# A change to a kernel

A Trainium2 kernel in raw Bass. Each change is traced through the code before it is run; then its result is given, and at the end why.

## The inputs

From the reference program:

~~~python
D_MODEL = 1024
BATCH = 1
SEQ = 512
DEPTH = 2
D_FF = 4 * D_MODEL
NORM_EPS = 1e-6
N_EVEN = (DEPTH + 1) // 2
N_ODD = DEPTH // 2
GDN_HEADS = 8
GDN_HEAD_DIM = 64
GDN_WIDTH = GDN_HEADS * GDN_HEAD_DIM
GDN_CONV = 4
GDN_CHUNK = 64
SC_WIDTH = D_MODEL - GDN_WIDTH
SC_CONV = 3
EVEN_IN = 4 * GDN_WIDTH + 2 * GDN_HEADS + 3 * SC_WIDTH
NSA_HEADS = 16
NSA_HEAD_DIM = D_MODEL // NSA_HEADS
NSA_KV_GROUPS = 4
NSA_HPG = NSA_HEADS // NSA_KV_GROUPS
NSA_KV_WIDTH = NSA_KV_GROUPS * NSA_HEAD_DIM
CMP_BLOCK = 32
CMP_STRIDE = 16
CMP_HIDDEN = 256
SEL_BLOCK = 64
N_SELECT = 16
WINDOW = 512
Q_BLOCK = 128
ODD_IN = NSA_HEADS * NSA_HEAD_DIM + 6 * NSA_KV_WIDTH + 3 * NSA_HEADS
ROPE_THETA = 500000.0
ROPE_DIM = NSA_HEAD_DIM // 4
N_HEADS = D_MODEL // 128
QK_NOPE_DIM = 64
QK_ROPE_DIM = 32
QK_HEAD_DIM = QK_NOPE_DIM + QK_ROPE_DIM
V_HEAD_DIM = 64
ATTN_WIDTH = N_HEADS * V_HEAD_DIM
Q_LORA_RANK = D_MODEL // 4
KV_LORA_RANK = D_MODEL // 4
ROPE_THETA_2 = 10000.0
N_BRANCHES = 2
def setup_inputs(seed=0):
    out = dict(first_inputs(seed))
    for name, value in second_inputs(seed + 1).items():
        if name != "x":
            out[name + "_2"] = value
    return out
def setup_inputs(seed=0):
    import zlib
    import numpy as np
    out = dict(_drawn_inputs(seed))
    spreads = {}
    factors = {'mix_norm': 4.146,
     'mlp_norm': 5.125,
     'final_norm': 5.281,
     'ev_o_norm': 8.0,
     'od_cmp_pos': 3.553,
     'norm_g_2': 4.035,
     'q_latent_g_2': 8.0,
     'kv_latent_g_2': 8.0,
     'w_uq_2': 3.502,
     'q_head_g_2': 8.0,
     'k_head_g_2': 8.0,
     'b_merge_2': 7.545}
    for name, (base, spread) in spreads.items():
        noise = np.random.default_rng([zlib.crc32(name.encode()), seed]).standard_normal(out[name].shape)
        drawn = base * np.exp(spread * noise) if base else spread * noise
        out[name] = jnp.asarray(drawn.astype(out[name].dtype))
    for name, factor in factors.items():
        out[name] = (out[name] * factor).astype(out[name].dtype)
    return out
~~~

## The kernel

This version passes the check below. Parts that the changes do not touch are left out, as marked.

~~~python
import numpy as np
from concourse import mybir
F32 = mybir.dt.float32
F32R = mybir.dt.float32r
BF16 = mybir.dt.bfloat16
ACT = mybir.ActivationFunctionType
ALU = mybir.AluOpType
AX = mybir.AxisListType.X
P = 128
T = 512
D = 1024
KT = D // P
NT = T // P
FF_PARTS = 8
RING = 3
# ... lines 16 to 24 left out
FG = 4
FK = T // 2 // P
# ... lines 27 to 29 left out
MLA_ITEMS = [(2 * jj + s, qt) for jj in range(2) for qt in range(NT) for s in range(2)]
MLA_QUADS = len(MLA_ITEMS) // 2
# ... lines 32 to 148 left out
    for key, half in NSA_FRONT:
# ... lines 150 to 249 left out
    if key[0] in ("kk1", "kk2", "qk"):
        return [(key[0], 2 * key[1] + s) for s in range(2)]
    if key[0] in ("y5", "d5"):
# ... lines 253 to 264 left out
HALF = T // 2
# ... lines 266 to 272 left out
SUM_BANKS, INPUT_BANKS, DOWN_BANKS = (4, 5), (6, 7), (6, 7)
# ... lines 274 to 276 left out
FIRST_TILES = [(0, 0), (0, 1), (0, 2), (0, 3), (1, 0), (1, 1)]
UP_PAIRS = [(part, g) for part in range(1, FF_PARTS) for g in range(2)][1:]
PLAIN_GATES = 2
GATE_PAIRS = [(branch, p) for branch in range(2) for p in range(PAIRS)][PLAIN_GATES:]
GATE_INPUT_BANKS = [(6, 7), (4, 5)] * 2
UP_SUMS = 4 * len(UP_PAIRS)
def plan_core():
    block, bank, split, beside, early = {}, {}, {}, {}, set()
# ... lines 285 to 288 left out
        take(key, b, key in early or pool == 1 and key[0] not in ("lat", "hs2", "kpe"))
    def take(key, b, announced=True):
        bank[key] = (b, uses[b], fills[b])
        uses[b] += 1
        fills[b] += announced
# ... lines 294 to 300 left out
        for key in keys:
# ... lines 302 to 304 left out
    def scratch(*key):
        use(key, 1)
    def splits(*keys):
        for key in keys:
# ... lines 309 to 323 left out
        key, b = ("tile", layer, part, m), at_blocks(1)
        block[key] = (b, b)
        bank[key] = (m, uses[m], fills[m])
    def mlp(layer):
# ... lines 328 to 332 left out
        take(("ssq", n), NT - 1)
        for part, m in FIRST_TILES[:NT]:
            plain_tile(layer, part, m)
        for part in range(1, FF_PARTS + 1):
            for g in range(2):
# ... lines 338 to 349 left out
                for m in range(NT * g, NT * g + NT, 2):
# ... lines 351 to 353 left out
                    for i, key in enumerate(keys):
                        block[key] = (b, b)
                        take(key, DOWN_BANKS[i], i == 0)
    def merged(l, branch, p, first_bank):
# ... lines 358 to 360 left out
        for i, key in enumerate(keys):
# ... lines 362 to 365 left out
            else:
                take(key, first_bank + i, i == 0)
    def gates(l):
        for p in range(PLAIN_GATES):
            for m in (2 * p, 2 * p + 1):
                key, b = ("ga", l, m), at_blocks(1)
                block[key] = (b, b)
                take(key, m % 2, False)
            merged(l, 0, p, 2)
        for branch, p in GATE_PAIRS:
            key = ("gate", l, branch, p)
            block[key] = (at_blocks(2), 0)
            for b in range(4):
                take((*key, b), b, b < 3)
# ... lines 380 to 382 left out
    for t, tile in enumerate(GDN_TILES):
        gemm([tile], 1)
        for k in range(KT):
            for task in BESIDE.get((t, k), ()):
                for s, key in enumerate(banks_of(task)):
                    take(key, scratch_bank(task) + s, task[0] != "l2")
        if t == 11:
            for s in range(2):
                take(("inv", s), 6 + s, False)
# ... lines 392 to 395 left out
    for ch in range(NT):
        if ch:
            take(("ws", ch), 6)
        take(("o", ch), 4 + ch % 2)
        if ch:
            take(("on", ch - 1), 7, False)
        if ch < NT - 1:
            take(("ds", ch), 6)
    take(("on", NT - 1), 7, False)
# ... lines 405 to 409 left out
    take(("squares", 1), SQUARES_BANK, False)
    mlp(0)
    take(("squares", 2), SQUARES_BANK, False)
# ... lines 413 to 417 left out
    for key, half in NSA_FRONT:
# ... lines 419 to 423 left out
    scratch("rcol")
    scratch("gateT")
    gemm([("ks", 1)], 1)
    scratch("kcb")
    scratch("vcb")
    each("kw", n=2)
    gemm([("v", tt) for tt in range(NT)], 4)
    for qt in range(NT):
        scratch("sc", qt)
    for keys in BESIDE_V:
        for key in keys:
            scratch(*key)
    for j in range(8):
        take(("o1", j), 2 + j % 2, False)
# ... lines 438 to 441 left out
    take(("squares", 3), SQUARES_BANK, False)
    mlp(1)
    take(("squares", "final"), SQUARES_BANK, False)
    norm("final")
    for l in range(LAYERS2):
# ... lines 447 to 451 left out
        for which in (1, 0):
            scratch("lat", l, which)
# ... lines 454 to 459 left out
        scratch("hs2", l, "rope")
        for i in range(4):
            scratch("hs2", l, "k", i)
        scratch("hs2", l, "q")
        each("za", l, n=4)
        each("zf", l, n=4)
        for j in range(4):
            take(("o2", l, j), j % 2, False)
        for n in range(len(MLA_ITEMS)):
            take_pair(("s2", l, n), (2, 4)[n % 2])
# ... lines 470 to 476 stand in the diff
            early.update([("f", l, g)] if g < FG - 1 else [])
            block[("f", l, g)] = (at, at)
            take(("f", l, g), g, g < FG - 1)
        at += 1
        splits(*[("t2", l, i) for i in range(PAIRS)])
# ... lines 482 to 484 left out
    sums = [block[key][0] + n for kind in ("up", "gate") for key in block if key[0] == kind for n in range(2)]
    return block, bank, split, beside, early, at, sums
class Core:
    pass
def place(nc, c):
# ... lines 490 to 498 left out
    c.u_ends, c.u_sums, c.y_ends = [c.tiny[:, n:n + 2 * FG] for n in (40, 48, 56)]
# ... lines 500 to 506 left out
    c.raw, at = put("raw", [P, RING, TILES * P], at)
    c.w_hi, at = put("w_hi", [P, RING, TILES * P], at, F32R)
    c.w_lo, at = put("w_lo", [P, RING, TILES * P], at, F32R)
# ... lines 510 to 541 left out
    c.t_hi, o = put("t_hi", [P, PAIRS, 4, HALF], aligned(o), F32R)
    c.t_lo, o = put("t_lo", [P, PAIRS, 4, HALF], o, F32R)
    c.part, o = put("part", [P, 3, HALF], o)
    c.first, o = put("first", [P, 2, HALF], o)
# ... lines 546 to 568 left out
    c.S, o = put("S", [P, 4, P], h)
# ... lines 570 to 610 left out
    c.d_hi, _ = put("d_hi", [P, FK, FG, 2 * P], o, F32R)
    c.d_lo, _ = put("d_lo", [P, FK, FG, 2 * P], o + 8192, F32R)
# ... lines 613 to 615 left out
    c.k2, o = put("k2", [P, 4, T], o)
# ... lines 617 to 626 left out
    c.u_odd = [odd[g // 2][:, g % 2, :] for g in range(FG)]
# ... lines 628 to 634 left out
    c.u_f, _ = put("u_f", [P, 4, T], a + 16384 + 8192)
# ... lines 636 to 656 left out
def add_semaphores(nc, ctx, c):
    def sem(name):
        return ctx.enter_context(nc.semaphore(name))
    c.raw_loaded = [sem(f"raw_loaded_{i}") for i in range(RING)]
# ... lines 661 to 672 left out
    c.w_lo_ready = sem("w_lo_ready")
    c.block_used = sem("block_used")
    c.w21_ready = sem("w21_ready")
    c.weight_sums = sem("weight_sums")
# ... lines 677 to 686 left out
    c.vector_step = sem("vector_step")
# ... lines 688 to 753 left out
    c.d_hi_ready = sem("d_hi_ready")
# ... lines 755 to 760 left out
    c.u_even_ready = sem("u_even_ready")
# ... lines 762 to 765 left out
def program_tensor(pe, nc, c, block, bank, split, beside, early, sum_blocks):
    mm = nc.tensor.matmul
    ident, ones = c.common[:, 0:P], c.ones_r[:, :].bitcast(F32)
    sums = [0]
    def claim(key):
        b, n, _ = bank[key]
        if n:
            pe.wait_ge(c.bank_read[b], n)
        return c.psum[b]
# ... lines 775 to 781 left out
    def fill(key):
        return c.bank_filled[bank[key][0]]
    def read(key):
        b, n, _ = bank[key]
        pe.wait_ge(c.bank_read[b], n + 1)
    def three(out, w_hi, w_lo, x_hi, x_lo, first, last, shared=False):
        mm(out, w_hi, x_lo, start=first, stop=False, skip_group_check=shared)
        mm(out, w_lo, x_hi, start=False, stop=False, skip_group_check=shared)
        return mm(out, w_hi, x_hi, start=False, stop=last, skip_group_check=shared)
    def gemm(key, x_hi, x_lo, tile0=0, needs=None, cols=T, view=None, beside=None, width=P):
# ... lines 792 to 794 left out
        for k in range(len(x_hi)):
# ... lines 796 to 805 left out
            elif key in early and k == len(x_hi) - 1:
                ins.then_inc(fill(key), 1)
# ... lines 808 to 828 left out
    def sum_rounded(key, over, n=1):
# ... lines 830 to 837 left out
    def sum_squares(key, over, n=1, rows=P):
# ... lines 839 to 844 left out
    def norm_sum(n):
# ... lines 846 to 848 left out
        if n in TOTALS:
            mm(out[:, :], c.ones_r[:, :], c.total_hi[:, :], start=True, stop=False)
            mm(out[:, :], c.ones_r[:, :], c.norm_r[:, i % 2, :], start=False, stop=True).then_inc(fill(("ssq", n)), 1)
        else:
            mm(out[:, :], ones, c.norm[:, i % 2, :], start=True, stop=True).then_inc(fill(("ssq", n)), 1)
# ... lines 854 to 859 left out
    def seven(key, half, t_hi, t_lo, w_sums, free=None, ready=None):
# ... lines 861 to 944 left out
    def gates(key):
# ... lines 946 to 960 left out
        ins.then_inc(fill(key), 1)
    def grams(name, p):
# ... lines 963 to 967 left out
        for t in chunks:
            for s, r in enumerate(pair):
                ins = mm(outs[s][:, t], c.qkv[r, 4 + p, t], c.qkv[r, p if name == "qk" else 4 + p, t], start=True, stop=True)
                if t is chunks[-1]:
                    ins.then_inc(fill(keys[s]), 1)
    def turned(key, i):
# ... lines 974 to 978 left out
        ins.then_inc(fill(key), 1)
    blocks_of = [(s, ch, 4 * s + ch) for ch in range(NT) for s in range(2)]
    def inverse_64(p):
# ... lines 982 to 986 left out
        for s, ch, n in blocks_of:
            for a in range(2):
# ... lines 989 to 991 left out
                if n == 7:
                    ins.then_inc(fill(keys[a]), 1)
    def inverse_64_out(p):
# ... lines 995 to 998 left out
        for s, ch, n in blocks_of:
# ... lines 1000 to 1003 left out
            if n == 7:
                ins.then_inc(fill(keys[1]), 1)
            ins = mm(outs[0][0:32, cols], c.Y5[32:64, cols], first, start=True, stop=True)
        ins.then_inc(fill(keys[0]), 1)
    def inverse_128(p):
# ... lines 1009 to 1012 left out
        ins.then_inc(fill(("y6", p)), 1)
    def inverse_128_out(p):
# ... lines 1015 to 1020 left out
        ins.then_inc(fill(("d6", p)), 1)
    def solved_values(p):
# ... lines 1023 to 1027 left out
        ins.then_inc(fill(("u", p)), 1)
    def solved_keys(p):
# ... lines 1030 to 1033 left out
        ins.then_inc(fill(("w", p)), 1)
# ... lines 1035 to 1071 left out
    def step_out(ch):
# ... lines 1073 to 1078 left out
        ins.then_inc(fill(("o", ch)), 1)
    def step_state(ch):
# ... lines 1081 to 1084 left out
        ins.then_inc(fill(("ds", ch)), 1)
# ... lines 1086 to 1095 left out
    for ch in range(1, NT):
# ... lines 1097 to 1103 left out
        ins.then_inc(fill(("ws", ch)), 1)
# ... lines 1105 to 1143 left out
    for key, half in NSA_FRONT:
# ... lines 1145 to 1149 left out
    pe.wait_ge(c.norm_ready, NORMS.index(2) + 1)
    for tt in range(NT):
        ins = mm(out[:, tt:tt + 1], c.norm[0:1, NORMS.index(2) % 2, tt * P:tt * P + P], ones[0:1, 0:1], start=True, stop=True)
    ins.then_inc(fill(("rcol",)), 1)
# ... lines 1154 to 1157 left out
    ins.then_inc(fill(("gateT",)), 1)
# ... lines 1159 to 1164 left out
    ins.then_inc(fill(("kcb",)), 1)
# ... lines 1166 to 1173 left out
    ins.then_inc(fill(("vcb",)), 1)
    def block_scores(qt):
# ... lines 1176 to 1179 left out
        ins.then_inc(fill(("sc", qt)), 1)
# ... lines 1181 to 1188 left out
    def beside_values(k):
        for name, i in BESIDE_V[k]:
# ... lines 1191 to 1194 left out
            ins.then_inc(fill(("pcT", i)), 1)
# ... lines 1196 to 1199 left out
    def block_values(j):
        outs[j] = claim(("o1", j))
# ... lines 1202 to 1204 left out
    for i in range(len(NSA_ITEMS) + 3):
        if i < len(NSA_ITEMS):
# ... lines 1207 to 1219 left out
            ins.then_inc(fill(("s1", i)), 1)
        if 2 <= i < len(NSA_ITEMS) + 2:
# ... lines 1222 to 1229 left out
            ins.then_inc(fill(("t1", n)), 1)
# ... lines 1231 to 1255 left out
    k2 = {n: c.phase2[:, a:a + w] for n, (a, w) in PHASE2.items()}
    for l in range(LAYERS2):
        for name, n in (("ckv", 2), ("cq", 2), ("kpe", 1), ("uf", 4)):
            for i in range(n):
# ... lines 1260 to 1264 left out
                if name == "uf" and i < 2:
                    at, out = sums[0], claim(("lat", l, 1 - i))
                    pe.wait_ge(c.latent_added, 2 * l + i + 1)
                    mm(out[:, :], ones, c.sq[:, at % 2, :], start=True, stop=True).then_inc(c.sq_used, 2)
                    sums[0] += 2
        rope_rows_in = slice(MLA_NOPE, MLA_QK)
        out = claim(("hs2", l, "rope"))
        pe.wait_ge(c.sq_ready, sums[0] + 1)
        mm(out[:, :], ones[rope_rows_in, :], c.sq[rope_rows_in, sums[0] % 2, :], start=True, stop=True).then_inc(c.sq_used, 1)
        sums[0] += 1
# ... lines 1275 to 1285 left out
        def query_sums(first, last):
            if not q_sums:
                q_sums.append(claim(("hs2", l, "q"))[:, 0:NT * MLA_H].rearrange("p (n h) -> p n h", n=NT))
            for i in range(first, last):
                at = sums[0]
                pe.wait_ge(c.sq_ready, at + 1)
                over, h0, n = (k2["blk32_4"], 4 * i, 4) if i < 2 else (c.blk64_2_r[:, 0:P:64].bitcast(F32), 2 * (i - 2), 2)
# ... lines 1293 to 1296 left out
                sums[0] += 1
        b = block[("v2", l, 0)][0]
        pe.wait_ge(c.w_lo_ready, b + 1)
        for tt in range(NT):
            out, t = claim(("v2", l, tt)), slice(tt * P, tt * P + P)
            for k in range(2):
                w = slice(k * T, k * T + T)
                ins = three(out[:, :], c.cn_hi[:, 2 + k, t], c.cn_lo[:, 2 + k, t], c.w_hi[:, b % RING, w], c.w_lo[:, b % RING, w],
                            k == 0, k == 1)
            ins.then_inc(fill(("v2", l, tt)) if tt < NT - 1 else c.block_used, 1)
        query_sums(0, 2)
        def scores(quad):
# ... lines 1309 to 1311 left out
            t, keys = slice(qt * P, qt * P + P), [("s2", l, 2 * quad + i) for i in range(2)]
# ... lines 1313 to 1321 left out
            for n, (q, k) in enumerate(((q_lo, k_hi), (q_hi, k_lo), (q_hi, k_hi))):
                for i in range(2):
# ... lines 1324 to 1326 left out
                    if n == 2:
                        ins.then_inc(fill(keys[i]), 1)
        def turned_probs(n):
            out = claim_pair(("t2", l, n))
            for s in range(2):
# ... lines 1332 to 1334 left out
                ins.then_inc(fill(("t2", l, n)) if s else c.half_turned, 1)
        outs = {}
        def values(n):
            j, qt = MLA_ITEMS[n]
            if qt == 0:
                outs[j] = claim(("o2", l, j))
            read(("t2", l, n))
            for kt in range(NT):
                for s in range(2):
                    h = 2 * j + s
                    ins = mm(outs[j][64 * s:64 * s + 64, qt * P:qt * P + P], c.v2[:, kt, h * 64:h * 64 + 64],
# ... lines 1346 to 1351 stand in the diff
                    read(("v2", l, tt))
                scores(0)
            if z == 7 and k == 3:
                turned_probs(0)
                scores(1)
        for z in range(8):
            gemm((("za", "zf")[z // 4], l, z % 4), h_hi, h_lo, beside=lambda k: first_items(z, k))
            if z in (1, 2):
                query_sums(2 * z, 2 * z + 2)
        for q in range(1, MLA_QUADS + 2):
            if 1 < q < MLA_QUADS:
                scores(q)
            if 1 < q <= MLA_QUADS:
# ... lines 1365 to 1382 stand in the diff
        for g in range(FG):
            for k in range(FK):
                read(("dd", l, g, k))
                for part in range(2):
                    t, w, d = [slice(at, at + n) for at, n in ((part * HALF, HALF), (k * T + part * HALF, HALF), (part * P, P))]
                    ins = three(outs[g][:, t], c.d_hi[:, k, g, d], c.d_lo[:, k, g, d], c.w_hi[:, b % RING, w], c.w_lo[:, b % RING, w],
                                k == part == 0, k == FK - 1, shared=True)
                if k == FK - 1:
                    ins.then_inc(fill(("f", l, g)) if g < FG - 1 else c.block_used, 1)
# ... lines 1392 to 1417 left out
    key = {1: ("out", 0, k), 2: ("down", 0, FF_PARTS - 1, k), 3: ("out", 1, k), "final": ("down", 1, FF_PARTS - 1, k),
           5: ("out2", 0, k)}[n]
# ... lines 1420 to 1430 left out
def source_numbers(split):
    return {key: n for n, key in enumerate(k for k in split if k[0] == "cn")}
def program_scalar(act, nc, c, block, bank, split, beside, early, n_blocks, sums, squares_behind):
    f = nc.scalar.activation
    source = source_numbers(split)
    pa = {n: c.params[:, a:a + w] for n, (a, w) in PARAMS.items()}
# ... lines 1437 to 1443 stand in the diff
            if b >= RING:
                act.wait_ge(c.block_used, b - RING + 1)
# ... lines 1446 to 1452 stand in the diff
                cols, to = slice(SUM_BLOCK, end), slice(SUM_BLOCK - PAIR_SHIFT, end - PAIR_SHIFT)
                ins = f(c.w_hi[:, b % RING, to], c.raw[:, b % RING, cols], ACT.Copy)
                cols = slice(end, n)
            if cols.start < n:
# ... lines 1457 to 1462 stand in the diff
            return
        count["w21"] += 1
        act.wait_ge(c.raw_loaded[b % RING], 16 * (b // RING + 1))
        if i:
            act.wait_ge(c.s_lo_ready, i)
# ... lines 1468 to 1472 left out
        f(c.psum[SUM_BANKS[0]][:, 0:SUM_BLOCK], c.raw[:, b % RING, 0:SUM_BLOCK], ACT.Copy).then_inc(c.w21_ready, 1)
    def sums_hi(b):
        i = sums.index(b)
        if count["s_hi"] > i:
            return
        count["s_hi"] += 1
        act.wait_ge(c.weight_sums, i + 1)
        if i > 1:
            act.wait_ge(c.block_used, sums[i - 2] + 1)
        f(sum_slots(c, i)[0][:, i % 2, :], c.pairs[SUM_BANKS[0] // 2][:, :, :].rearrange("p b t -> p (b t)"), ACT.Copy).then_inc(c.s_hi_ready, 1)
    def product(key):
        weights(block[key][1] + 2)
        if key in early:
# ... lines 1486 to 1488 left out
    def filled(key):
        b, _, n = bank[key]
        act.wait_ge(c.bank_filled[b], n + 1)
        return c.psum[b]
    def read(key):
        b, n, _ = bank[key]
        act.wait_ge(c.bank_read[b], n + 1)
    def release(key):
        return c.bank_read[bank[key][0]]
# ... lines 1498 to 1516 left out
    def log_mean(dst, key, width, n=1, rows=P):
# ... lines 1518 to 1522 left out
        for key, out in zip(keys, outs):
            log_mean(out, key, width, n)
        for key, out in zip(keys, outs):
# ... lines 1526 to 1528 left out
    def hi(key, dst, after=None):
        if after:
            read(after)
        elif key in source:
            act.wait_ge(c.split_src, source[key] + 1)
        f(dst, c.stage[:, split[key] % 3, :], ACT.Copy).then_inc(c.split_hi, 1)
    def norm_square(n, k):
# ... lines 1536 to 1549 left out
        if k == SQUARES and n in TOTALS:
            act.wait_ge(c.total_ready, TOTALS.index(n) + 1)
# ... lines 1552 to 1559 left out
    def norm_root(n):
        out = c.norm[:, NORMS.index(n) % 2, :]
# ... lines 1562 to 1570 left out
    def passed(*key):
        weights(block[key][1] + 2)
    def passed(*key):
        weights(block[key][1] + 2)
    def mlp(layer):
        norm_n = 2 * layer + 1
        tile, first_pair = [block[("tile", layer, *key)][0] for key in FIRST_TILES], block[("up", layer, *UP_PAIRS[0])][0]
# ... lines 1578 to 1593 left out
        weights(tile[2])
        gained(0)
        input_sums_hi(0)
        weights(tile[3])
# ... lines 1598 to 1600 left out
        weights(tile[4])
# ... lines 1602 to 1605 left out
        weights(tile[5])
# ... lines 1607 to 1609 left out
        weights(tile[5] + 1)
        squared(0, 3, 3)
        w21(first_pair)
        weights(tile[5] + 2)
        sums_hi(first_pair)
        squared(1, 0, 0)
        w21(first_pair + 1)
# ... lines 1617 to 1620 left out
        for n, (part, g) in enumerate(UP_PAIRS):
# ... lines 1622 to 1629 left out
            f(c.first[:, n % 2, :], filled((*key, 0))[:, 0:HALF], ACT.Copy).then_inc(c.first_ready, 1)
# ... lines 1631 to 1791 left out
        key, cols = ("ya", ch), slice(ch * P, ch * P + P)
# ... lines 1793 to 1833 left out
        key, rows = rope_tiles[i]
# ... lines 1835 to 1858 left out
    key = ("kcb",)
# ... lines 1860 to 1871 left out
        key = ("pcT", qt)
# ... lines 1873 to 1883 left out
    weights(first + 2)
# ... lines 1885 to 1893 left out
    weights(first + 3)
# ... lines 1895 to 1906 left out
    for i in range(len(NSA_ITEMS) + 3):
# ... lines 1908 to 1921 left out
        if i in (5, 11):
            weights(first + 4 + i // 6)
# ... lines 1924 to 1933 left out
    for l in range(LAYERS2):
        first = block[("ckv", l, 0)][1]
        weights(first + 2)
        if l == 0:
            norm_root("final")
            weights(first + 3)
            for k in range(KT):
                norm_tile(4, k, split_too=False)
                if k == 4:
                    weights(first + 4)
            weights(first + 5)
# ... lines 1945 to 1994 left out
        def key_hi(i):
            act.wait_ge(c.heads_full, 6 * l + 3 + i)
            f(c.k_hi[:, i, :], c.k2[:, i, :], ACT.Copy).then_inc(c.heads_hi, 1)
# ... lines 1998 to 2010 left out
        key, q_root = ("hs2", l, "q"), c.q_root[:, :, :].rearrange("p n h -> p (n h)")
# ... lines 2012 to 2021 left out
        def probs(n):
            key = ("s2", l, n)
# ... lines 2024 to 2031 left out
            out = c.pairs[bank[key][0] // 2]
            act.wait_ge(c.half_turned, base + n + 1)
            f(c.probT2[:, n % 2, 0, :], out[:, 0, :], ACT.Copy)
            filled(key)
            f(c.probT2[:, n % 2, 1, :], out[:, 1, :], ACT.Copy).then_inc(release(key), 1)
# ... lines 2037 to 2042 stand in the diff
            if q < MLA_QUADS:
                probs(2 * q)
            if q == MLA_QUADS - 1:
                turned_back(2 * q - 1)
            if q < MLA_QUADS:
                probs(2 * q + 1)
# ... lines 2049 to 2066 stand in the diff
                for b in banks:
                    act.wait_ge(c.bank_read[b], beside[("gates", l, b)])
            else:
                act.wait_ge(c.split_lo, split[("t2", l, i - 2)] + 1)
            f(c.psum[banks[1]][:, HALF:T], c.h_hi[:, 2 * i, HALF:T].bitcast(F32), ACT.Copy).then_inc(c.gained, 1)
        def inputs_hi(i):
# ... lines 2073 to 2084 left out
        act.wait_ge(c.d_hi_ready, (l + 1) * FG * FK)
        for g in range(FG):
            even, y = product(("f", l, g))[:, 0:HALF], c.u_f[:, g, :]
            at_0, at_end = c.y_ends[:, g:g + 1], c.y_ends[:, FG + g:FG + g + 1]
            f(y[:, HALF:HALF + 1], at_end, ACT.Identity, bias=at_0)
            f(y[:, 0:HALF], even, ACT.Identity, bias=at_0).then_inc(c.even_ready, 1)
        def rows_hi(g):
            act.wait_ge(c.rows_gated, l * FG + g + 1)
            f(c.a_hi[:, 4 + g, :], c.u_f[:, g, :], ACT.Copy).then_inc(c.rows_hi, 1)
# ... lines 2094 to 2097 left out
        first_pair, first = block[("gate", l, *GATE_PAIRS[0])][0], block[("ga", l, 0)][0]
        weights(first + 2)
        inputs(1)
        inputs(2)
        weights(first + 3)
# ... lines 2103 to 2106 left out
        weights(first + 4)
        inputs_hi(2)
        plain_gate(1)
        inputs(3)
        rows_hi(2)
        rows_hi(3)
        weights(first + 5)
# ... lines 2114 to 2124 stand in the diff
            ahead = n + 1 < len(GATE_PAIRS)
            if ahead:
                w21(at + 3)
            weights(at + 2)
            if branch and p:
                merged_hi(2 * p - 2)
                merged_hi(2 * p - 1)
            if ahead:
                sums_hi(at + 3)
            f(c.first_g[:, n % 2, :], filled((*key, 0))[:, 0:HALF], ACT.Copy).then_inc(c.first_ready, 1)
            if ahead:
                w21(at + 4)
            weights(at + 3)
# ... lines 2138 to 2140 left out
            if ahead:
                sums_hi(at + 4)
            weights(at + 4)
# ... lines 2144 to 2150 left out
def program_vector(dve, nc, c, block, bank, split, early, sums):
    v = nc.vector
    tt_op, stt = v.tensor_tensor, v.scalar_tensor_tensor
# ... lines 2154 to 2158 left out
        if key in early:
# ... lines 2160 to 2162 left out
    def filled(key):
        b, _, n = bank[key]
        dve.wait_ge(c.bank_filled[b], n + 1)
        return c.psum[b]
    def read(key):
        b, n, _ = bank[key]
        dve.wait_ge(c.bank_read[b], n + 1)
    def release(key):
        return c.bank_read[bank[key][0]]
# ... lines 2172 to 2179 left out
    def stage(key, writes=True):
# ... lines 2181 to 2183 left out
    def lo(key, hi, dst):
        dve.wait_ge(c.split_hi, split[key] + 1)
        tt_op(dst, stage(key, False), hi.bitcast(F32), ALU.subtract).then_inc(c.split_lo, 1)
    def norm_lo(n, k):
        h = 4 if n == "final" else n
        dve.wait_ge(c.split_hi, split[("h", h, k)] + 1)
        stt(c.h_lo[:, k, :], c.x[:, k, :], norm_gain(c, pa, n, k), c.h_hi[:, k, :].bitcast(F32), ALU.mult, ALU.subtract)\
# ... lines 2191 to 2195 left out
    def add_square(n):
# ... lines 2197 to 2203 left out
        elif n not in TOTALS:
            tt_op(c.norm[:, NORMS.index(n) % 2, :], total[:, :], c.sq[:, i % 2, :], ALU.add).then_inc(release(("squares", n)), 1)
        else:
            tt_op(total[:, :], total[:, :], c.sq[:, i % 2, :], ALU.add).then_inc(c.total_ready, 1)
            dve.wait_ge(c.total_hi_ready, TOTALS.index(n) + 1)
            tt_op(c.norm_r[:, NORMS.index(n) % 2, :], total[:, :], c.total_hi[:, :].bitcast(F32), ALU.subtract)\
                .then_inc(release(("squares", n)), 1)
        count["norm_sum"] += 1
    def root(n):
        i = NORMS.index(n)
# ... lines 2214 to 2232 left out
    def weight_sums(b):
        i, slot = sums.index(b), b % RING
        w21, w12, w22, w11 = [c.raw[:, slot, n * SUM_BLOCK:(n + 1) * SUM_BLOCK] for n in range(4)]
        s1, s3, s2, s4 = [c.psum[SUM_BANKS[n // 2]][:, n % 2 * HALF:n % 2 * HALF + HALF] for n in range(4)]
        dve.wait_ge(c.w21_ready, i + 1)
        tt_op(s3, w11, s1, ALU.subtract)
        first = marked(tt_op(s1, s1, w22, ALU.add))
        after(first)
        second = marked(tt_op(s2, s1, w11, ALU.subtract))
        after(second)
        tt_op(s4, w12, s2, ALU.subtract).then_inc(c.weight_sums, 1)
    def weight_sums_lo(b):
        i = sums.index(b)
        dve.wait_ge(c.s_hi_ready, i + 1)
        high, low = [t[:, i % 2, :] for t in sum_slots(c, i)]
        tt_op(low, c.pairs[SUM_BANKS[0] // 2][:, :, :].rearrange("p b t -> p (b t)"), high.bitcast(F32), ALU.subtract)\
            .then_inc(c.s_lo_ready, 1)
    def pair_outputs(key, n, first, parts):
        left, right = slice(0, HALF), slice(HALF, T)
# ... lines 2252 to 2267 left out
    def mlp(layer, next_norm):
        norm_n, first_pair = 2 * layer + 1, block[("up", layer, *UP_PAIRS[0])][0]
        left, right = slice(0, HALF), slice(HALF, T)
        def input_sums(i):
# ... lines 2272 to 2274 left out
            t1 = marked(stt(d[:, left], x1[:, right], g1, b[:, left], ALU.mult, ALU.subtract))
            stt(d[:, right], x2[:, right], g2, b[:, right], ALU.mult, ALU.subtract)
            after(t1)
            t2 = marked(stt(b[:, left], x2[:, right], g2, d[:, left], ALU.mult, ALU.subtract))
            after(t2)
            stt(b[:, right], x2[:, left], g2, b[:, left], ALU.mult, ALU.subtract).then_inc(c.t_ready, 1)
        def input_sums_lo(i):
            dve.wait_ge(c.split_hi, split[("t", norm_n, i)] + 1)
            hi_part, lo_part = [t[:, i, :, :].rearrange("p b t -> p (b t)") for t in (c.t_hi, c.t_lo)]
            tt_op(lo_part, c.pairs[INPUT_BANKS[0] // 2][:, :, :].rearrange("p b t -> p (b t)"), hi_part.bitcast(F32), ALU.subtract)                .then_inc(c.split_lo, 1)
        def rectified(b):
            stt(c.psum[b][:, :], c.psum[b][:, :], 0.0, r, ALU.max, ALU.mult).then_inc(c.relu_ready, 1)
        def squared_lo(part, m, b):
            dve.wait_ge(c.split_hi, split[("a", layer, part, m)] + 1)
            at = part % 2 * NT + m
            tt_op(c.a_lo[:, at, :], c.psum[b][:, :], c.a_hi[:, at, :].bitcast(F32), ALU.subtract).then_inc(c.split_lo, 1)
# ... lines 2291 to 2352 left out
    key = ("ab",)
# ... lines 2354 to 2360 left out
        key, u = ("qkv", i), c.sc[:, n % 2, :]
# ... lines 2362 to 2452 left out
        key, y = ("l2", i), c.qkv[:, i, :]
# ... lines 2454 to 2525 left out
        o, key = c.psum[bank[("o", ch)][0]], ("ya", ch)
# ... lines 2527 to 2532 left out
        key, cols = ("ya", ch), slice(ch * P, ch * P + P)
# ... lines 2534 to 2574 left out
    key = ("gl_gates",)
# ... lines 2576 to 2598 left out
    for key, half in NSA_FRONT:
# ... lines 2600 to 2615 left out
    def block_shift(qt):
# ... lines 2617 to 2623 left out
        tt_op(scores, scores, top.unsqueeze(2).to_broadcast([P, NSA_H, N_CMP]), ALU.subtract).then_inc(c.cmp_shift, 1)
# ... lines 2625 to 2659 left out
    for i, (kind, n) in enumerate(NSA_PARTS):
        dve.wait_ge(c.score_hi, i + 1)
        src, hi_part, lo_part = [nsa_part(t, n) for t in ((c.keys, c.keys_hi, c.keys_lo) if kind == "keys" else (c.q, c.q_hi1, c.q_lo1))]
        tt_op(lo_part, src, hi_part.bitcast(F32), ALU.subtract).then_inc(c.score_lo, 1)
# ... lines 2664 to 2667 left out
    def out_parts(j):
        dve.wait_ge(c.attn_hi, j + 1)
        tt_op(c.a_lo[:, j, :], c.psum[bank[("o1", j)][0]][:, :], c.a_hi[:, j, :].bitcast(F32), ALU.subtract)\
# ... lines 2671 to 2703 left out
    k2 = {n: c.phase2[:, a:a + w] for n, (a, w) in PHASE2.items()}
    for l in range(LAYERS2):
# ... lines 2706 to 2713 left out
        pe_rows, swapped, key, k_gain = slice(MLA_NOPE, MLA_QK), slice(MLA_QK, P), ("kpe", l, 0), pa["k_head"][:, l:l + 1]
# ... lines 2715 to 2723 left out
        stt(t0, c.kpe[pe_rows, :], k_gain[pe_rows, :], k2["cos4"][pe_rows, :], ALU.mult, ALU.mult).then_inc(c.kpe_ready, 1)
        stt(t1, c.kpe[swapped, :], k_gain[swapped, :], k2["sin4"][swapped, :], ALU.mult, ALU.mult)
        nope_gain = c.tiny[:, 32 + l:33 + l]
        tt_op(nope_gain, pa["q_nope"][:, l:l + 1], pa["k_nope"][:, l:l + 1], ALU.mult)
        def group_out(g):
            key = ("uf", l, g)
            tt_op(c.u_f[:, g, :], product(key)[:, :], r, ALU.mult).then_inc(release(key), 1)
        def group_parts(g):
            u = c.u_f[:, g, :]
            read(("uf", l, g))
            step(tt_op(c.u_odd[g][:, :], u[:, 1:HALF + 1], u[:, T - 1:HALF - 1:-1], ALU.subtract))
            tt_op(u[:, 1:T // 2], u[:, 1:T // 2], u[:, T - 1:T // 2:-1], ALU.add).then_inc(c.u_even_ready, 1)
# ... lines 2736 to 2754 left out
        rope_sum, key = c.norm[:, 1 - NORMS.index(4 + l) % 2, :], ("hs2", l, "rope")
# ... lines 2756 to 2769 left out
        for i in range(2):
# ... lines 2771 to 2774 left out
            stt(t, t, pa["q_swap"][:, l:l + 1], k2["sin4"], ALU.mult, ALU.mult)
            step(stt(y, y, pa["q_pe"][:, l:l + 1], k2["cos4"], ALU.mult, ALU.mult))
            tt_op(y, y, t, ALU.add).then_inc(c.heads_full, 1)
        for i in range(4):
# ... lines 2779 to 2782 left out
            stt(c.k2[:, i, :], c.kn[i], nope_gain, c.k_root[:, i, :], ALU.mult, ALU.mult).then_inc(c.heads_full, 1)
# ... lines 2784 to 2787 left out
        for jj in range(2):
            both = (2 * jj, 2 * jj + 1)
            halves.append([(c.q2_r[:, 4 + i, :], c.q2[:, 4 + i, :], c.q_hi[:, i, :]) for i in both])
            halves.append([(c.k2_r[:, i, :], c.k2[:, i, :], c.k_hi[:, i, :]) for i in both]
                          + [(c.k2_pe_r[:, jj, :], c.k2_pe[:, jj, :], rope_hi[jj])])
        n = 12 * l
        for z, tiles_lo in enumerate(halves):
            gate_tile(1 + z)
            for low, full, high in tiles_lo:
                n += 1
                dve.wait_ge(c.heads_hi, n)
                ins = tt_op(low, full, high.bitcast(F32), ALU.subtract)
            if z in (2, 4):
                ins.then_inc(c.heads_ready, 1)
        base = l * len(MLA_ITEMS)
        dve.wait_ge(c.z_ready, 2 * l + 1)
        dve.wait_ge(c.q_root_ready, l + 1)
        def gated_out(j):
            dve.wait_ge(c.attn_out, 8 + 4 * l + j + 1)
            if j == 3:
# ... lines 2808 to 2813 stand in the diff
                    key, (j, qt), nb = ("s2", l, n), MLA_ITEMS[n], c.nb2[:, n % 3, 0:2]
                    filled(key)
                    step(v.reduce_max(nb, c.pairs[bank[key][0] // 2][:, :, :], axis=AX, negate=True))
                    tt_op(nb, nb, c.q_root[:, qt, 2 * j:2 * j + 2], ALU.mult).then_inc(c.nb2_ready, 1)
                for n in (2 * q, 2 * q + 1):
                    read(("s2", l, n))
                    step(v.reciprocal(c.nb2[:, n % 3, 4:6], c.nb2[:, n % 3, 2:4]))
                    for s in range(2):
                        e = c.prob2[n % 3][:, s, :]
                        v.tensor_scalar(e, e, c.nb2[:, n % 3, 4 + s:5 + s], None, ALU.mult).then_inc(c.prob2_ready, 1)
            if q < 2:
                gate_tile(6 + q)
            if q == 2:
                by_parity = c.u_f[:, :, 1:HALF + 1].rearrange("p g (m s) -> p g s m", s=2)
# ... lines 2828 to 2843 stand in the diff
            (high_1, high_2), (low_1, low_2) = [[t[:, 2 * i + n, :].bitcast(F32) for n in range(2)] for t in (c.h_hi, c.h_lo)]
            dve.wait_ge(c.gained, 2 * PAIRS + l * PAIRS + i + 1)
            after(marked(tt_op(d[:, right], d[:, right], low_1[:, right], ALU.add)))
            t1 = marked(tt_op(d[:, left], d[:, right], high_1[:, left], ALU.subtract))
            t3 = marked(tt_op(d[:, right], high_2[:, right], d[:, right], ALU.subtract))
            after(t1)
            t1 = marked(tt_op(d[:, left], d[:, left], low_1[:, left], ALU.subtract))
# ... lines 2851 to 2853 left out
            after(marked(tt_op(b[:, left], high_2[:, right], d[:, left], ALU.subtract)))
            after(marked(tt_op(b[:, left], b[:, left], low_2[:, right], ALU.add)))
            after(marked(tt_op(b[:, right], high_2[:, left], b[:, left], ALU.subtract)))
            tt_op(b[:, right], b[:, right], low_2[:, left], ALU.add).then_inc(c.t_ready, 1)
        def inputs_lo(i):
            dve.wait_ge(c.split_hi, split[("t2", l, i)] + 1)
            hi_part, lo_part = [t.rearrange("p b t -> p (b t)") for t in (c.t2_hi[:, i], c.t2_lo[i])]
            tt_op(lo_part, c.pairs[GATE_INPUT_BANKS[i][0] // 2][:, :, :].rearrange("p b t -> p (b t)"), hi_part.bitcast(F32), ALU.subtract)\
# ... lines 2862 to 2864 left out
        def gate_rooted(branch, m, key, out=None):
# ... lines 2866 to 2877 left out
        def merged_lo(m):
            dve.wait_ge(c.split_hi, split[("m", l, m)] + 1)
            tt_op(c.m_lo[m], c.psum[bank[("y", l, 1, m)][0]][:, :], c.m_hi[m].bitcast(F32), ALU.subtract).then_inc(c.split_lo, 1)
        for g in range(FG):
            key = ("f", l, g)
            odd, y = c.psum[bank[key][0]], c.u_f[:, g, :]
            dve.wait_ge(c.even_ready, l * FG + g + 1)
            after(marked(tt_op(y[:, HALF + 1:T], y[:, HALF - 1:0:-1], odd[:, T - 1:HALF:-1], ALU.subtract)))
            tt_op(y[:, 0:HALF], y[:, 0:HALF], odd[:, HALF:T], ALU.add).then_inc(release(key), 1)
        inputs(0)
        inputs_lo(0)
        first_pair = block[("gate", l, *GATE_PAIRS[0])][0]
# ... lines 2890 to 2902 left out
        weight_sums(first_pair)
        weight_sums_lo(first_pair)
        plain_gate(3)
        gated(0, 2)
        weight_sums(first_pair + 1)
        gated(0, 3)
        weight_sums_lo(first_pair + 1)
        for n, (branch, p) in enumerate(GATE_PAIRS):
# ... lines 2911 to 2913 left out
            if ahead:
                weight_sums(at + 3)
# ... lines 2916 to 2924 left out
            if ahead:
                weight_sums(at + 4)
# ... lines 2927 to 2937 left out
def rope_keys_hi(c, l):
    return [c.k_pe_hi[:, :], c.norm_r[:, 1 - NORMS.index(4 + l) % 2, :]]
def squares_before(l):
    return 8 + 4 + l * (4 + 1 + 4 + 6)
def build(nc, in_x, in_weights, in_common, in_phase0, in_phase1, in_phase2, in_params, out):
    from contextlib import ExitStack
    block, bank, split, beside, early, n_blocks, sums = plan_core()
    assert in_weights.shape[0] == n_blocks, (in_weights.shape, n_blocks)
    ctx = ExitStack()
    with ctx:
# ... lines 2948 to 2954 left out
        c.psum = [c.pairs[i // 2][:, i % 2, :] for i in range(8)]
# ... lines 2956 to 2958 left out
        def _(sp):
            for k in range(2):
                sp.dma_start(c.x[:, k, :], in_x[k * P:(k + 1) * P, :]).then_inc((c.x_loaded[0], c.x_second)[k], 16)
                if k == 0:
                    sp.dma_start(c.raw[:, 0, 0:TILES * AB_ROWS], in_weights[0][:, 0:TILES * AB_ROWS]).then_inc(c.raw_loaded[0], 16)
            for i in range(1, KT // 2):
                sp.dma_start(c.x[:, 2 * i:2 * i + 2, :], in_x[2 * i * P:2 * (i + 1) * P, :].rearrange("(k p) t -> p k t", p=P))\
                    .then_inc(c.x_loaded[i], 16)
            for b in range(1, RING):
                sp.dma_start(c.raw[:, b, :], in_weights[b]).then_inc(c.raw_loaded[b], 16)
            sp.dma_start(c.common[:, :], c.in_common).then_inc(c.common_loaded, 16)
            sp.dma_start(c.params[:, PARAMS_FIRST:], c.in_params[:, PARAMS_FIRST:]).then_inc(c.params_rest, 16)
            sp.dma_start(c.phase0[:, :], c.in_phase0).then_inc(c.phase0_loaded, 16)
            for b in range(RING, n_blocks):
                sp.wait_ge(c.w_lo_ready, b - RING + 1)
                sp.dma_start(c.raw[:, b % RING, :], in_weights[b]).then_inc(c.raw_loaded[b % RING], 16)
            for m in range(KT):
                bnk, use, _ = bank[("out2", LAYERS2 - 1, m)]
                sp.wait_ge(c.bank_read[bnk], use + 1)
                sp.dma_start(out[m * P:m * P + P, :], c.x[:, m, :]).then_inc(c.out_written, 16)
            sp.wait_ge(c.out_written, 16 * KT)
        squares_behind = []
        @blocks.scalar
        def _(act):
            program_scalar(act, nc, c, block, bank, split, beside, early, n_blocks, sums, squares_behind)
        @blocks.gpsimd
        def _(pool):
            def low_part(slot, first, end, shift):
                to = slice(first - shift, end - shift)
                return nc.gpsimd.tensor_tensor(c.w_lo[:, slot, to], c.raw[:, slot, first:end],
                                               c.w_hi[:, slot, to].bitcast(F32), ALU.subtract)
            def square_low(i):
                pool.wait_ge(c.sq_ready, i + 1)
                nc.gpsimd.tensor_tensor(c.sq_lo[:, i % 2, :], c.sq[:, i % 2, :], c.sq_hi[:, i % 2, :].bitcast(F32), ALU.subtract)\
                    .then_inc(c.sq_lo_ready, 1)
            def attention_low(l, j):
                pool.wait_ge(c.oa_hi, 4 * l + j + 1)
                nc.gpsimd.tensor_tensor(c.a_lo[:, j, :], c.stage[:, j % 3, :], c.a_hi[:, j, :].bitcast(F32), ALU.subtract)\
                    .then_inc(c.oa_lo, 1)
            def rows_gate(l, g):
                key, y = ("f", l, g), c.u_f[:, g, :]
# ... lines 3000 to 3002 left out
            def rows_low(l, g):
                pool.wait_ge(c.rows_hi, l * FG + g + 1)
                nc.gpsimd.tensor_tensor(c.a_lo[:, 4 + g, :], c.u_f[:, g, :], c.a_hi[:, 4 + g, :].bitcast(F32),
                                        ALU.subtract).then_inc(c.rows_lo, 1)
            first_gate = {block[("ga", l, 0)][0]: l for l in range(LAYERS2)}
            for b in range(n_blocks):
# ... lines 3009 to 3020 left out
                if b in sums:
                    end = 4 * SUM_BLOCK if sums.index(b) % 2 else 3 * SUM_BLOCK
                    ins = low_part(b % RING, SUM_BLOCK, end, PAIR_SHIFT)
                if end < n:
                    ins = low_part(b % RING, end, n, 0)
                ins.then_inc(c.w_lo_ready, 1)
        @blocks.vector
        def _(dve):
            program_vector(dve, nc, c, block, bank, split, early, sums)
        @blocks.tensor
        def _(pe):
            program_tensor(pe, nc, c, block, bank, split, beside, early, sums)
# ... lines 3033 to 3047 left out
~~~

## The check

Each version is built for the chip and then run in the instruction-level simulator with its race detector on. The run must end, and the outputs must be finite and agree with the reference within bounds. A version can fail by a data race, a semaphore race, a deadlock, NaN or inf, wrong values, a read of memory that it has not written, or a refusal by the build. The simulator fills memory that was never written with NaN and refuses most reads of bytes that still belong to an earlier tile.

## Change 1, to the kernel above

~~~diff
--- before.py
+++ after.py
@@ -470,7 +470,7 @@
             take_pair(("t2", l, n), 6)
         for g in range(FG):
             for k in range(FK):
-                scratch("dd", l, g, k)
+                take(("dd", l, g, k), 2 + (FK * g + k) % 4)
         for b in range(4, 8):
             beside[("gates", l, b)] = uses[b]
         for g in range(FG):
@@ -1346,6 +1346,14 @@
                              c.probT2[:, n % 2, s, kt * P:kt * P + P], start=kt == 0, stop=kt == NT - 1)
             if qt == NT - 1:
                 ins.then_inc(c.attn_out, 1)
+        def folded(g):
+            for k in range(FK):
+                key, t = ("dd", l, g, k), slice(k * P, k * P + P)
+                out = claim(key)
+                if g == k == 0:
+                    mm(out[:, HALF:HALF + 2 * FG], k2["dft_d"][:, 0:P], c.u_ends, start=True, stop=True)
+                mm(out[:, 0:P], c.u_f[:, g, 1 + k * P:1 + k * P + P], k2["dft_d"][:, 0:P], start=True, stop=True)
+                mm(out[:, P:2 * P], c.u_odd[g][:, t], k2["dft_d"][:, P:2 * P], start=True, stop=True).then_inc(fill(key), 1)
         def first_items(z, k):
             if z == 6 and k == 3:
                 for tt in range(NT):
@@ -1365,18 +1373,15 @@
                 turned_probs(2 * q - 2)
             if q > 1:
                 values(2 * q - 3)
+            if q == MLA_QUADS:
+                pe.wait_ge(c.u_even_ready, (FG + 1) * (l + 1))
+                read(("s2", l, 2 * q - 2))
+                folded(0)
             if q <= MLA_QUADS:
                 turned_probs(2 * q - 1)
                 values(2 * q - 2)
-        pe.wait_ge(c.u_even_ready, (FG + 1) * (l + 1))
-        for g in range(FG):
-            for k in range(FK):
-                key, t = ("dd", l, g, k), slice(k * P, k * P + P)
-                out = claim(key)
-                if g == k == 0:
-                    mm(out[:, HALF:HALF + 2 * FG], k2["dft_d"][:, 0:P], c.u_ends, start=True, stop=True)
-                mm(out[:, 0:P], c.u_f[:, g, 1 + k * P:1 + k * P + P], k2["dft_d"][:, 0:P], start=True, stop=True)
-                mm(out[:, P:2 * P], c.u_odd[g][:, t], k2["dft_d"][:, P:2 * P], start=True, stop=True).then_inc(fill(key), 1)
+        for g in range(1, FG):
+            folded(g)
         outs = [claim(("f", l, g)) for g in range(FG)]
         b = block[("f", l, 0)][0]
         pe.wait_ge(c.w_lo_ready, b + 1)
@@ -1437,7 +1442,7 @@
     eps = pa["eps"]
     count = {"w": 0, "w21": 0, "s_hi": 0, "sq": 0, "used": 0, "rstd": 0, "step": 0, "norm_sq": 0}
     reader = [None, None]
-    def weights(upto):
+    def weights(upto, sums_first=True):
         while count["w"] <= min(upto, n_blocks - 1):
             b = count["w"]
             act.wait_ge(c.raw_loaded[b % RING], 16 * (b // RING + 1))
@@ -1446,7 +1451,8 @@
             n = TILES * (P if b else AB_ROWS)
             if b in sums:
                 w21(b)
-                sums_hi(b)
+                if sums_first:
+                    sums_hi(b)
             cols = slice(0, n)
             if b in sums:
                 end = 4 * SUM_BLOCK if sums.index(b) % 2 else 3 * SUM_BLOCK
@@ -1457,6 +1463,8 @@
                 ins = f(c.w_hi[:, b % RING, cols], c.raw[:, b % RING, cols], ACT.Copy)
             ins.then_inc(c.w_hi_ready, 1)
             count["w"] += 1
+            if b in sums:
+                sums_hi(b)
     def w21(b):
         i = sums.index(b)
         if count["w21"] > i:
@@ -2037,6 +2045,12 @@
         def attn_hi(j):
             read(("o2", l, j))
             f(c.a_hi[:, j, :], c.stage[:, j % 3, :], ACT.Copy).then_inc(c.oa_hi, 1)
+        def folded_hi(g):
+            for k in range(FK):
+                out = filled(("dd", l, g, k))
+                if g == k == 0:
+                    f(c.y_ends, out[:, HALF:HALF + 2 * FG], ACT.Copy)
+                f(c.d_hi[:, k, g, :], out[:, 0:2 * P], ACT.Copy).then_inc(c.d_hi_ready, 1)
         for q in range(MLA_QUADS + 1):
             if q:
                 turned_back(2 * q - 2)
@@ -2049,18 +2063,16 @@
             if q == 0:
                 passed("zf", l, 3)
             elif q != MLA_QUADS - 1:
+                if q == MLA_QUADS:
+                    folded_hi(0)
                 turned_back(2 * q - 1)
             if q in (5, 6):
                 attn_hi(q - 5)
+        weights(block[("f", l, 0)][0] + 2)
         attn_hi(2)
-        weights(block[("f", l, 0)][0] + 2)
+        for g in range(1, FG):
+            folded_hi(g)
         attn_hi(3)
-        for g in range(FG):
-            for k in range(FK):
-                out = filled(("dd", l, g, k))
-                if g == k == 0:
-                    f(c.y_ends, out[:, HALF:HALF + 2 * FG], ACT.Copy)
-                f(c.d_hi[:, k, g, :], out[:, 0:2 * P], ACT.Copy).then_inc(c.d_hi_ready, 1)
         def inputs(i):
             banks = GATE_INPUT_BANKS[i]
             if i < 2:
@@ -2114,11 +2126,10 @@
         inputs_hi(3)
         plain_gate(2)
         w21(first_pair)
-        weights(first_pair)
+        weights(first_pair, sums_first=False)
         plain_gate(3)
         w21(first_pair + 1)
-        sums_hi(first_pair + 1)
-        weights(first_pair + 1)
+        weights(first_pair + 1, sums_first=False)
         for n, (branch, p) in enumerate(GATE_PAIRS):
             key = ("gate", l, branch, p)
             at = block[key][0]
@@ -2808,6 +2819,12 @@
                 dve.wait_ge(c.oa_lo, 4 * l + 1)
             tt_op(c.stage[:, j % 3, :], c.psum[bank[("o2", l, j)][0]][:, :], c.z_a[:, j, :], ALU.mult)\
                 .then_inc(release(("o2", l, j)), 1)
+        def folded_lo(g):
+            for k in range(FK):
+                key = ("dd", l, g, k)
+                dve.wait_ge(c.d_hi_ready, (l * FG + g) * FK + k + 1)
+                tt_op(c.d_lo[:, k, g, :], c.psum[bank[key][0]][:, 0:2 * P], c.d_hi[:, k, g, :].bitcast(F32), ALU.subtract)\
+                    .then_inc(release(key), 1)
         for q in range(MLA_QUADS + 2):
             if q < MLA_QUADS:
                 for n in (2 * q, 2 * q + 1):
@@ -2828,16 +2845,12 @@
                 step(v.reduce_sum(c.u_sums.rearrange("p (g s) -> p g s", s=2), by_parity, axis=AX))
                 v.tensor_copy(c.u_ends[:, 0:FG], c.u_f[:, :, 0])
                 tt_op(c.u_ends[:, FG:2 * FG], c.u_sums[:, 1::2], c.u_sums[:, 0::2], ALU.subtract).then_inc(c.u_even_ready, 1)
+            if q == MLA_QUADS:
+                folded_lo(0)
             if q in (4, 5, 8, 9):
                 gated_out(q % 4 + (2 if q >= 8 else 0))
-        n = l * FG * FK
-        for g in range(FG):
-            for k in range(FK):
-                n += 1
-                key = ("dd", l, g, k)
-                dve.wait_ge(c.d_hi_ready, n)
-                tt_op(c.d_lo[:, k, g, :], c.psum[bank[key][0]][:, 0:2 * P], c.d_hi[:, k, g, :].bitcast(F32), ALU.subtract)\
-                    .then_inc(release(key), 1)
+        for g in range(1, FG):
+            folded_lo(g)
         def inputs(i):
             left, right = slice(0, HALF), slice(HALF, T)
             b, d = [c.psum[n] for n in GATE_INPUT_BANKS[i]]
~~~

### Trace

1. Hunks in order.
- Plan: `("dd", l, g, k)` moves from the rotating scratch pool to fixed banks `2 + (FK * g + k) % 4`.
- Tensor: the fold matmuls become `folded(g)`. `folded(0)` is issued inside quad step `q == MLA_QUADS`, the rest after the loop, with the wait on `u_even_ready` and a new `read(("s2", l, 2 * q - 2))`.
- Scalar `weights`: a new argument `sums_first`. `sums_hi(b)` may run after the `w_hi` copy instead of before it. Touches `raw`, `w_hi`, the sum slots, `w_hi_ready`, `weight_sums`.
- Scalar: `folded_hi(g)`, with group 0 inside step 8; `weights(f+2)` comes before `attn_hi(2)`; `attn_hi(3)` comes last.
- Scalar gates: `weights(first_pair, sums_first=False)` and `weights(first_pair + 1, sums_first=False)`; the explicit `sums_hi(first_pair + 1)` goes.
- Vector: `folded_lo(g)`, with group 0 inside step 8.

2. Fold banks. FK = 512//2//128 = 2, so the banks are (0,0)→2, (0,1)→3, (1,0)→4, (1,1)→5, (2,0)→2, (2,1)→3, (3,0)→4, (3,1)→5. The s2 pairs use `(2, 4)[n % 2]`: item 14 takes banks 2 and 3, item 15 takes 4 and 5. t2 holds 6 and 7, and o2 holds 0 and 1. The plan takes the dd keys after every s2 and t2 key and before the f keys, which matches the issue order within each of banks 2 to 5. Could bank 3 be written while item 14 is still in use? `read(("s2", l, 14))` precedes `folded(0)`. Bank 5 comes after `turned_probs(15)`, whose input probabilities derive from the scores of item 15. The second use of bank 2 claims on the release in `folded_lo(0)`. `beside[("gates", l, b)] = uses[b]` is taken after the dd keys, so it counts the new uses of banks 4 and 5. Closed.

3. Does step 8 hang? Tensor at q = 8: `turned_probs(14)`, `values(13)`, `folded(0)`, `turned_probs(15)`, `values(14)`. Scalar at q = 8: `turned_back(14)`, no probs, `folded_hi(0)`, `turned_back(15)`. Vector at q = 8: `folded_lo(0)`, then `gated_out(2)`. `turned_back(14)` needs `turned_probs(14)`, issued before the fold. `folded_hi(0)` needs only the fold. `folded_lo(0)` needs only `d_hi_ready`. `gated_out(2)` needs items 8, 10, 12 and 14, and `values(14)` follows `turned_back(14)`. `u_even_ready` comes from vector work before step 8. No cycle.

4. After the loop, scalar runs `weights(f+2)`, `attn_hi(2)`, `folded_hi(1..3)`, `attn_hi(3)`. Vector at q = 9 runs `gated_out(3)`, which waits `oa_lo >= 4l+1`, that is on Pool's `attention_low(l, 0)`. Its `oa_hi` increment was issued at q = 5. If Pool must first produce `w_lo` for block f, the matching `w_hi` is issued before `attn_hi(2)`. The `block_used` wait of `weights(f+2)` for the third block is on f-1, a block whose products precede the attention tail. Vector then reaches `folded_lo(1)`, which frees the banks tensor needs. `attn_hi(3)` waits only on `gated_out(3)`. No cycle in the printed lines.

5. Fold data: `d_hi_ready` thresholds in `folded_lo` are `(l*4+g)*2+k+1`, in the same sequence as the old running count: layer 0 ends at 8, layer 1 runs 9 to 16. Scalar's later wait `(l + 1) * FG * FK` is 8 or 16. Counts agree. The overlay under `d_hi` and `d_lo` rests on left-out lines. Group 0 now writes there before items 14 and 15 finish, and nothing printed shows a live tile beneath it.

6. Now `weights`. For a sum block under the old code: `w21(b)`, `sums_hi(b)`, the `w_hi` copies, `.then_inc(c.w_hi_ready, 1)`. `sums_hi` waits `c.weight_sums >= i+1`. Vector raises that on the last op of `weight_sums(b)`, which reads `w11`, `w22` and `w12` from `c.raw[:, slot, ...]`. So `w_hi_ready` for b came only after the vector reads of raw slot b%3.

7. Who overwrites that slot? SP: `sp.wait_ge(c.w_lo_ready, b - RING + 1)`, then the DMA into `c.raw[:, b % RING, :]`. With RING = 3, block b+3 is loaded once `w_lo_ready` is at least b+1. Pool raises that after `low_part`, which consumes `w_hi` of block b. SP has no wait on `weight_sums`, so the old ordering of vector's reads before the reload ran through scalar's `sums_hi` and then `w_hi_ready`.

8. New order with b = first_pair+1, index i. Scalar: `w21(b)` raises `w21_ready` to i+1; `weights(b, sums_first=False)` makes the `w_hi` copies and raises `w_hi_ready`; only then does `sums_hi(b)` wait on `weight_sums`. Pool subtracts and raises `w_lo_ready` to b+1. SP starts the load of block b+3 into raw slot b%3. Meanwhile vector runs `plain_gate(3)`, `gated(0, 2)` and only then `weight_sums(first_pair + 1)`, reading the same slot. Does some other wait order it? `w21(b)` waits `s_lo_ready >= i`, which proves vector is done with the sums of first_pair, not of b. The raw and block_used waits in `weights` concern block b's own load and block b-3. None covers vector's reads.

9. The same holds for b = first_pair: `w_hi_ready` precedes the wait on `weight_sums`, and SP may reload that slot with block first_pair+3. The trailing `sums_hi(b)` in `weights` protects later scalar work, but `w_hi_ready` has already been raised.

10. Could Pool's left-out lines before `if b in sums:` hold a wait on `weight_sums`? They are not shown; `low_part` itself reads only `raw` and `w_hi`, neither of which depends on vector's sums. Every other printed site keeps the old order: in the pair loop `sums_hi(at + 3)` precedes `weights(at + 3)`, and default calls keep `sums_first=True`. The Trainium skill's overview states that engines run independently and synchronise only through semaphores, so speed alone gives no order between a vector read and a DMA write.

11. Other effects of the late `sums_hi`: the PSUM sum banks stay held, since vector's `weight_sums_lo` waits `s_hi_ready`, and the next `w21` waits `s_lo_ready`. No hang: vector's `weight_sums` itself needs only `w21_ready`, raised before the copies.

12. Weighing. The early fold closes on its bank claims, the added read of item 14 and the wait order of step 8. The reordered `weights` removes the only printed chain from vector's reads of `raw` to the reload of that slot, on both layers and for two blocks each. The remaining doubt is an unseen wait on Pool. The forecast is a data race on `c.raw` between `weight_sums` and the DMA of block b+3.

Verdict before the run: it fails with a data race (chance of passing: 13 in 100).

### Result

The version failed with a data race.

~~~text
RaceCondition: Single-core race (core 0)
WRITE(raw_56) without proper synchronization with prior op READ(raw_56) which is DVE instruction #1717, but this WRITE is only synchronized with DVE instructions through #1714. The current op is SDMA packets on HWDGE queue of SP (qSPDynamicHW) engines 0,1,2,3,4,5,6,7,8,9,10,11,12,13,14,15 (#241 on engine 0).
Prior Instruction I-8256 : DVE TensorTensor wait:S[vector_step]>=501 out=[dt.float32@banks4_set+512:[[1024, 128], [1, 256]]] in=[dt.float32@banks4_set:[[1024, 128], [1, 256]], dt.float32@raw_56_set+2816:[[3072, 128], [1, 256]]] op=AluOpType.subtract  update:S[vector_step]++1
Current Instruction I-661 :  SP DMACopy wait:S[w_lo_ready]>=231 out=[dt.float32@raw_56_set+2048:[[3072, 128], [1, 1024]]] in=[dt.float32@in_weights_set+30539776:[[1024, 128], [1, 1024]]] queue=qSPDynamicHW mode=Copy oob_is_err=True cce_op=AluOpType.bypass single_packet=False ant_dge_precooked=True  update:S[raw_loaded_2]+=16
~~~

## Trying a fix

Steps 7 to 9 found it. DVE #1717 is `second` in `weight_sums`, reading `w11` of block 230 in `raw` slot 2; SP's write is block 233, released by `w_lo_ready` 231. The reload needs vector's completion; SP, the sole overwriter, can await `weight_sums` without delaying `w_hi`.

~~~diff
--- before.py
+++ after.py
@@ -2985,4 +2985,6 @@
             for b in range(RING, n_blocks):
                 sp.wait_ge(c.w_lo_ready, b - RING + 1)
+                if b - RING in sums:
+                    sp.wait_ge(c.weight_sums, sums.index(b - RING) + 1)
                 sp.dma_start(c.raw[:, b % RING, :], in_weights[b]).then_inc(c.raw_loaded[b % RING], 16)
             for m in range(KT):
~~~

The last vector read of each sum block raises `weight_sums`, so both early blocks of both layers are covered. The counts come in the order of `sums`, all from vector, so later increments are ordered. The new risk is a stalled SP queue, but the work before `weight_sums(first_pair + 1)` uses only blocks below the delayed reload. Left-out tensor waits on the rounded sums could still hide a second fault. Chance of passing: 83 in 100.

The patched version passed the check.

The run confirms that waiting on `weight_sums` closes the reported race; the patched version was not run on a chip. It cures the fault. The early `w_hi` copies stay, but the reload of a sum block's slot, and SP's loads queued behind it, now follow the vector reads again. A wait on Pool before `w_lo_ready` would be another place. The forecast's claim about the blocks used before `weight_sums(first_pair + 1)` rests partly on left-out lines.

## Why change 1 failed

The deciding rule, from the Trainium skill's overview, is that engines synchronise only through semaphores and unsynchronised access to the same memory is a real hazard. Before the change, `sums_hi(b)` stood ahead of the `w_hi` copies, so the chain to the reload carried the vector reads with it. On a chip, the sums could take in weights of the block loaded later.

The trace in hindsight. Steps 7 to 9 decided it, and they hold. The doubt in step 10, a wait hidden in Pool's left-out lines, is settled: none ordered this pair. Step 5 rested on left-out overlays of `d_hi` and `d_lo`; the patched version keeps the early fold and passes in the simulator, which does not settle the chip. The trace named no second fault, and the run showed none.

To carry over. When a wait is moved behind the increment that lets a DMA refill a ring slot, list every engine that reads the slot and check that the refill still waits for each, including readers that were covered only through the moved wait.
